# Pool-branch input projection moved onto the un-normalised activations, with the row scale applied on VectorE at PSUM evacuation and the pool split buffers re-placed

A Trainium2 kernel in raw Bass, reviewed for correctness before it was run.

## The reference

~~~python
import jax, jax.numpy as jnp
from jax import lax
import numpy as np
D_MODEL = 1024
BATCH = 1
SEQ = 512
DEPTH = 2
CHUNK = 64
Q_BLOCK = 128
PLE_DIM = 256
EPS = 1e-6
NEG_INF = -1e30
SGU_WIDTH = 512
SGU_GROUPS = 4
SGU_GROUP_DIM = SGU_WIDTH // SGU_GROUPS
SGU_BLOCK = 128
POOL_WINDOWS = (2, 4, 8, 16)
POOL_WIDTH = 512
POOL_GROUPS = len(POOL_WINDOWS)
POOL_GROUP_DIM = POOL_WIDTH // POOL_GROUPS
MLA_HEADS = 4
MLA_NOPE = 128
MLA_ROPE = 64
MLA_QK = MLA_NOPE + MLA_ROPE
MLA_V = 128
MLA_WIDTH = MLA_HEADS * MLA_V
MLA_Q_RANK = 256
MLA_KV_RANK = 128
ROPE_THETA = 10000.0
SB_HEADS = 4
SB_HEAD_DIM = 128
SB_WIDTH = SB_HEADS * SB_HEAD_DIM
N_BRANCH = 4
IN_SIZES = (SGU_WIDTH, SGU_WIDTH, SGU_WIDTH,
            POOL_WIDTH, POOL_WIDTH,
            MLA_Q_RANK, MLA_KV_RANK, MLA_ROPE, MLA_WIDTH,
            SB_WIDTH, SB_WIDTH, SB_WIDTH, SB_WIDTH,
            N_BRANCH * D_MODEL)
N_IN = sum(IN_SIZES)
kernel_name = 'hybrid_gated_parallel_streaming_block'
def rms_norm(x, g):
    xf = x.astype(jnp.float32)
    y = xf * lax.rsqrt(jnp.mean(xf * xf, axis=-1, keepdims=True) + EPS)
    return (y * g.astype(jnp.float32)).astype(x.dtype)
def layer_norm(x, g, b):
    xf = x.astype(jnp.float32)
    mu = jnp.mean(xf, axis=-1, keepdims=True)
    xc = xf - mu
    y = xc * lax.rsqrt(jnp.mean(xc * xc, axis=-1, keepdims=True) + EPS)
    return (y * g.astype(jnp.float32) + b.astype(jnp.float32)).astype(x.dtype)
def apply_rope(x, positions):
    half = x.shape[-1] // 2
    freqs = ROPE_THETA ** (-jnp.arange(half, dtype=jnp.float32) / half)
    ang = positions.astype(jnp.float32)[:, :, None] * freqs
    cos = jnp.cos(ang)[:, :, None, :]
    sin = jnp.sin(ang)[:, :, None, :]
    xf = x.astype(jnp.float32)
    x1, x2 = xf[..., :half], xf[..., half:]
    return jnp.concatenate([x1 * cos - x2 * sin, x2 * cos + x1 * sin], axis=-1).astype(x.dtype)
def sweep_query_blocks(block_fn, q):
    b, s, h, d = q.shape
    nb = s // Q_BLOCK
    qb = q.reshape(b, nb, Q_BLOCK, h, d).transpose(1, 0, 2, 3, 4)
    out = lax.map(block_fn, (qb, jnp.arange(nb)))
    return out.transpose(1, 0, 2, 3, 4).reshape(b, s, h, out.shape[-1])
def spatial_gating(u, v, ln_g, ln_b, w_s, b_s):
    b, s, _ = v.shape
    v = layer_norm(v, ln_g, ln_b)
    nb = s // SGU_BLOCK
    vb = v.reshape(b, nb, SGU_BLOCK, SGU_GROUPS, SGU_GROUP_DIM)
    pos_chunk = jnp.arange(SGU_BLOCK) // CHUNK
    mask = pos_chunk[None, :] <= pos_chunk[:, None]
    w = jnp.where(mask[None], w_s, jnp.zeros_like(w_s))
    mixed = jnp.einsum('gts,bnsgc->bntgc', w, vb) + b_s.T[None, None, :, :, None]
    return u * mixed.reshape(b, s, SGU_WIDTH)
def multiscale_pool(xb, w_pool, scale):
    b, s, _ = xb.shape
    xf = xb.astype(jnp.float32).reshape(b, s, POOL_GROUPS, POOL_GROUP_DIM)
    cs = jnp.cumsum(xf, axis=1)
    t = jnp.arange(s)
    pooled = []
    for g, win in enumerate(POOL_WINDOWS):
        csg = cs[:, :, g]
        lagged = jnp.pad(csg, ((0, 0), (win, 0), (0, 0)))[:, :s]
        count = jnp.minimum(t + 1, win).astype(jnp.float32)[None, :, None]
        pooled.append((csg - lagged) / count - xf[:, :, g])
    pooled = jnp.stack(pooled, axis=2)
    y = jnp.einsum('bsgc,gcd->bsgd', pooled, w_pool.astype(jnp.float32)).reshape(b, s, POOL_WIDTH)
    return (y * scale.astype(jnp.float32)).astype(xb.dtype)
def latent_attention(c_q, c_kv, c_kr, positions, cq_g, w_uq, ckv_g, w_ukv, qn_g, kn_g):
    b, s, _ = c_q.shape
    q = (rms_norm(c_q, cq_g) @ w_uq).reshape(b, s, MLA_HEADS, MLA_QK)
    kv = (rms_norm(c_kv, ckv_g) @ w_ukv).reshape(b, s, MLA_HEADS, MLA_NOPE + MLA_V)
    k_nope, v = kv[..., :MLA_NOPE], kv[..., MLA_NOPE:]
    k_rope = jnp.broadcast_to(c_kr[:, :, None, :], (b, s, MLA_HEADS, MLA_ROPE))
    k = jnp.concatenate([k_nope, k_rope], axis=-1)
    q = rms_norm(q, qn_g)
    k = rms_norm(k, kn_g)
    q = jnp.concatenate([q[..., :MLA_NOPE], apply_rope(q[..., MLA_NOPE:], positions)], axis=-1)
    k = jnp.concatenate([k[..., :MLA_NOPE], apply_rope(k[..., MLA_NOPE:], positions)], axis=-1)
    qf, kf, vf = q.astype(jnp.float32), k.astype(jnp.float32), v.astype(jnp.float32)
    key_chunk = jnp.arange(s) // CHUNK
    scale = MLA_QK ** -0.5
    def block(args):
        qi, i = args
        sc = jnp.einsum('bqhd,bkhd->bhqk', qi, kf) * scale
        q_chunk = (i * Q_BLOCK + jnp.arange(Q_BLOCK)) // CHUNK
        mask = key_chunk[None, :] <= q_chunk[:, None]
        w = jax.nn.softmax(jnp.where(mask, sc, NEG_INF), axis=-1)
        return jnp.einsum('bhqk,bkhd->bqhd', w, vf)
    o = sweep_query_blocks(block, qf)
    return o.reshape(b, s, MLA_WIDTH).astype(c_q.dtype)
def stick_breaking_attention(q, k, v):
    b, s, _ = q.shape
    qf = q.astype(jnp.float32).reshape(b, s, SB_HEADS, SB_HEAD_DIM)
    kf = k.astype(jnp.float32).reshape(b, s, SB_HEADS, SB_HEAD_DIM)
    vf = v.astype(jnp.float32).reshape(b, s, SB_HEADS, SB_HEAD_DIM)
    key_pos = jnp.arange(s)
    scale = SB_HEAD_DIM ** -0.5
    def block(args):
        qi, i = args
        z = jnp.einsum('bqhd,bkhd->bhqk', qi, kf) * scale
        q_pos = i * Q_BLOCK + jnp.arange(Q_BLOCK)
        strict = key_pos[None, :] < q_pos[:, None]
        log_keep = jnp.where(strict, jax.nn.log_sigmoid(-z), 0.0)
        after = lax.cumsum(log_keep, axis=3, reverse=True) - log_keep
        a = jnp.where(strict, jnp.exp(jax.nn.log_sigmoid(z) + after), 0.0)
        return jnp.einsum('bhqk,bkhd->bqhd', a, vf)
    o = sweep_query_blocks(block, qf)
    return o.reshape(b, s, SB_WIDTH).astype(q.dtype)
def setup_inputs(seed: int = 0) -> dict:
    key = jax.random.key(seed)
    ks = jax.random.split(key, 32)
    f32 = jnp.float32
    def nrm(k, shape, scale):
        return jax.random.normal(k, shape, f32) * scale
    def gain(k, shape):
        return 1.0 + 0.05 * jax.random.normal(k, shape, f32)
    x = jax.random.normal(ks[0], (BATCH, SEQ, D_MODEL), f32)
    p = jax.random.normal(ks[1], (DEPTH, BATCH, SEQ, PLE_DIM), f32)
    offsets = jax.random.randint(ks[2], (BATCH, 1), 0, 4096, dtype=jnp.int32)
    positions = (jnp.arange(SEQ, dtype=jnp.int32)[None, :] + offsets).astype(jnp.int32)
    return {
        'x': x,
        'p': p,
        'positions': positions,
        'norm_g': gain(ks[3], (DEPTH, D_MODEL)),
        'w_in': nrm(ks[4], (DEPTH, D_MODEL, N_IN), D_MODEL ** -0.5),
        'ln_v_g': gain(ks[5], (DEPTH, SGU_WIDTH)),
        'ln_v_b': nrm(ks[6], (DEPTH, SGU_WIDTH), 0.02),
        'sgu_w': nrm(ks[7], (DEPTH, SGU_GROUPS, SGU_BLOCK, SGU_BLOCK), SGU_BLOCK ** -0.5),
        'sgu_b': 1.0 + 0.1 * jax.random.normal(ks[8], (DEPTH, SGU_GROUPS, SGU_BLOCK), f32),
        'w_a_out': nrm(ks[9], (DEPTH, SGU_WIDTH, D_MODEL), SGU_WIDTH ** -0.5),
        'pool_w': nrm(ks[10], (DEPTH, POOL_GROUPS, POOL_GROUP_DIM, POOL_GROUP_DIM), POOL_GROUP_DIM ** -0.5),
        'pool_scale': 1.0 + 0.1 * jax.random.normal(ks[11], (DEPTH, POOL_WIDTH), f32),
        'w_b_out': nrm(ks[12], (DEPTH, POOL_WIDTH, D_MODEL), POOL_WIDTH ** -0.5),
        'cq_norm_g': gain(ks[13], (DEPTH, MLA_Q_RANK)),
        'w_uq': nrm(ks[14], (DEPTH, MLA_Q_RANK, MLA_HEADS * MLA_QK), MLA_Q_RANK ** -0.5),
        'ckv_norm_g': gain(ks[15], (DEPTH, MLA_KV_RANK)),
        'w_ukv': nrm(ks[16], (DEPTH, MLA_KV_RANK, MLA_HEADS * (MLA_NOPE + MLA_V)), MLA_KV_RANK ** -0.5),
        'q_norm_g': gain(ks[17], (DEPTH, MLA_QK)),
        'k_norm_g': gain(ks[18], (DEPTH, MLA_QK)),
        'w_c_out': nrm(ks[19], (DEPTH, MLA_WIDTH, D_MODEL), MLA_WIDTH ** -0.5),
        'w_d_out': nrm(ks[20], (DEPTH, SB_WIDTH, D_MODEL), SB_WIDTH ** -0.5),
        'w_o': nrm(ks[21], (DEPTH, D_MODEL, D_MODEL), D_MODEL ** -0.5),
        'w_ple': nrm(ks[22], (DEPTH, PLE_DIM, D_MODEL), PLE_DIM ** -0.5),
        'ple_norm_g': gain(ks[23], (DEPTH, D_MODEL)),
        'w_ple_gate': nrm(ks[24], (DEPTH, D_MODEL, D_MODEL), D_MODEL ** -0.5),
    }
def reference(x, p, positions, norm_g, w_in, ln_v_g, ln_v_b, sgu_w, sgu_b, w_a_out,
              pool_w, pool_scale, w_b_out, cq_norm_g, w_uq, ckv_norm_g, w_ukv,
              q_norm_g, k_norm_g, w_c_out, w_d_out, w_o, w_ple, ple_norm_g, w_ple_gate):
    b, s, d = x.shape
    split_at = [int(o) for o in np.cumsum(IN_SIZES)[:-1]]
    for i in range(DEPTH):
        h = rms_norm(x, norm_g[i])
        proj = h @ w_in[i]
        (a_u, a_v, a_z, b_x, b_z, c_q, c_kv, c_kr, c_z,
         d_q, d_k, d_v, d_z, gates) = jnp.split(proj, split_at, axis=-1)
        y_a = (spatial_gating(a_u, a_v, ln_v_g[i], ln_v_b[i], sgu_w[i], sgu_b[i])
               * jax.nn.silu(a_z)) @ w_a_out[i]
        y_b = (multiscale_pool(b_x, pool_w[i], pool_scale[i]) * jax.nn.silu(b_z)) @ w_b_out[i]
        y_c = (latent_attention(c_q, c_kv, c_kr, positions, cq_norm_g[i], w_uq[i],
                                ckv_norm_g[i], w_ukv[i], q_norm_g[i], k_norm_g[i])
               * jax.nn.silu(c_z)) @ w_c_out[i]
        y_d = (stick_breaking_attention(d_q, d_k, d_v) * jax.nn.silu(d_z)) @ w_d_out[i]
        g = jax.nn.sigmoid(gates).reshape(b, s, N_BRANCH, d)
        branches = jnp.stack([y_a, y_b, y_c, y_d], axis=2)
        merged = jnp.sum(g * branches, axis=2)
        x = x + merged @ w_o[i]
        e = p[i] @ w_ple[i]
        x = x + jax.nn.sigmoid(rms_norm(x, ple_norm_g[i]) @ w_ple_gate[i]) * e
    return x
_drawn_inputs = setup_inputs
def setup_inputs(seed=0):
    import zlib
    import numpy as np
    out = dict(_drawn_inputs(seed))
    spreads = {}
    factors = {'ln_v_g': 3.481,
     'ln_v_b': 8.0,
     'cq_norm_g': 8.0,
     'ckv_norm_g': 8.0,
     'q_norm_g': 8.0,
     'k_norm_g': 8.0,
     'ple_norm_g': 5.072}
    for name, (base, spread) in spreads.items():
        noise = np.random.default_rng([zlib.crc32(name.encode()), seed]).standard_normal(out[name].shape)
        drawn = base * np.exp(spread * noise) if base else spread * noise
        out[name] = __import__('jax').numpy.asarray(drawn.astype(out[name].dtype))
    for name, factor in factors.items():
        out[name] = (out[name] * factor).astype(out[name].dtype)
    return out
~~~

## The kernel before

This version passed the check below.

Parts that the change does not touch are left out, as marked.

~~~python
from contextlib import ExitStack
import numpy as np
import concourse.bass as bass
from concourse import mybir
F32 = mybir.dt.float32
F32R = mybir.dt.float32r
BF16 = mybir.dt.bfloat16
I32 = mybir.dt.int32
ALU = mybir.AluOpType
ACT = mybir.ActivationFunctionType
AXIS_X = mybir.AxisListType.X
P = 128
D_MODEL, SEQ, DEPTH = 1024, 512, 2
KD = D_MODEL // P
TB = SEQ // P
G = 4
PLE = 256
ROPE = 64
HALF = ROPE // 2
QK = P + ROPE
EPS = 1e-6
NEG = -1e30
Q_SCALE_C = QK ** -0.5
Q_SCALE_D = P ** -0.5
PAD = 16
WIN = PAD + SEQ
LAT = 448
PAIR = 2
A_U, A_V, A_Z, B_X, B_Z = 0, 512, 1024, 1536, 2048
C_Q, C_KV, C_KR, C_Z = 2560, 2816, 2944, 3008
D_Q, D_K, D_V, D_Z, GATES = 3520, 4032, 4544, 5056, 5568
SOURCES = 116
S_LAT, S_AV, S_AV3, S_BX, S_V, S_HEAD, S_BZ, S_CZ, S_M1, S_MIX, S_H2, S_M2, S_WO, S_PLE, S_GATE = (
    0, 4, 10, (7, 12, 16, 20), 8, 9, (11, 15, 19, 23), (14, 18, 22, 24), 25, 49, 50, 74, 98, 106, 108)
RING = 4
# ... lines 36 to 53 left out
ORDER = chunk_order()
ROWS_BY = "av2"
AT = {name: j for j, name in enumerate(ORDER)}
CHUNKS = len(ORDER)
# ... lines 58 to 63 left out
PC, PARAMS = columns(("norm", KD), ("ple", KD), ("pool", G), ("cq", 2), ("ckv", 1), ("qn", 1), ("qr", 1),
                     ("kn", 1), ("kr", 1))
CC, CONSTS = columns(("ident", P), ("ones", P), ("negtri", P), ("neg_i", P), ("mask_c", P), ("mask_d", P),
                     ("keep", 1), ("inv_edge", G * PAD), ("inv_win", G), ("freq", 1))
SM, SMALL = columns(("v", TB), ("eps_v", TB), ("root", TB), ("r", TB), ("lat_sum", 2 * TB), ("lat_root", 2 * TB),
# ... lines 69 to 71 left out
ROW_AT = {3: 0, 2: 512, 0: 896, 1: 1024}
COL_AT = {0: 0, 1: 512, 3: 896, 2: 1024}
TRI = 1280
BZ_BANKS, K_BANK = (7, 4, 6, 5), (6, 4)
MERGE_BANKS = (4, 5, 6, 0, 1, 2, 3, 7)
PIECES = ((0, 512), (512, 1024), (1024, TRI))
GROUPS = ((3,), (2, 0), (1,))
TWO_PI = (6.28125, 0.0019350051879882812, 3.019916050561733e-07)
PI_IN = 3.1415925
ROUND = 12582912.0
# ... lines 82 to 90 left out
def build(nc, x_in, p_in, pos_in, w_in, par_in, rows_in, const_in, out):
    ctx = ExitStack()
    with ctx:
        def sb(name, shape, dt=F32):
            return ctx.enter_context(nc.sbuf_tensor(name, shape, dt))
        K = 1024
        CH = 8 * P * 4
        ARENA = 85 * K
        WIDE = G * SEQ
        x = sb("x", [P, KD * SEQ])
        h_hi = sb("h_hi", [P, KD * SEQ], F32R)
        h_lo = sb("h_lo", [P, KD * SEQ], F32R)
        act_at = (nc.sbuf_base + 31) // 32 * 32
        sb("act", [P, 4 * WIDE])
        w_hi_t = [sb(f"w_hi{s}", [P, 8, P], F32R) for s in range(RING)]
        ident = sb("ident", [P, P])
        ones = sb("ones", [P, P])
        ones_r = sb("ones_r", [P, P], F32R)
        mask_d = sb("mask_d", [P, P])
        keep = sb("keep", [P, 1])
        edge = sb("edge", [P, G * PAD])
        cs_tok = sb("cs_tok", [P, TB, 2, HALF])
        gain_row = sb("gain_row", [P, 2, 2, HALF])
# ... lines 114 to 124 left out
        w_raw_t = [at(f"w_raw{s}", s * CH, [P, 8, P], F32, ring_at) for s in range(RING)]
        w_lo_t = [at(f"w_lo{s}", s * CH, [P, 8, P], F32R, ring_at) for s in range(RING)]
        def plan(start, stop, *items):
            made, o = [], start * K
# ... lines 129 to 135 left out
        pooled_t = at("pooled_t", 0, [P, WIDE], F32, act_at)
        sz_b = at("sz_b", 2 * WIDE * 4, [P, WIDE], F32, act_at)
        xb, trail_a, trail_b = plan(0, 13, ("xb", [G, WIN], F32), ("trail_a", [WIN], F32), ("trail_b", [WIN], F32))
        n_sq, n_acc, n_r = plan(24, 32, ("n_sq", [2, SEQ], F32), ("n_acc", [SEQ], F32), ("n_r", [SEQ], F32))
        n_hi, n_lo = plan(24, 28, ("n_hi", [SEQ], F32R), ("n_lo", [SEQ], F32R))
        cqn_hi, cqn_lo, ckvn_hi, ckvn_lo = plan(
            24, 36, ("cqn_hi", [2, SEQ], F32R), ("cqn_lo", [2, SEQ], F32R), ("ckvn_hi", [SEQ], F32R),
            ("ckvn_lo", [SEQ], F32R))
        vn_hi, vn_lo, rows, mix_off, ln_t = plan(
            36, 58, ("vn_hi", [TB, SEQ], F32R), ("vn_lo", [TB, SEQ], F32R), ("rows", [SEQ], F32),
            ("mix_off", [G, P], F32), ("ln_t", [P], F32))
        lat_t, krs, r_b, n_t, xh = plan(
            58, 79, ("lat_t", [TB, 3 * P], F32), ("krs", [TB, 2, HALF], F32), ("r_b", [SEQ], F32),
            ("n_t", [2, SEQ], F32), ("xh", [TB, SEQ], F32))
        (lat_sq,) = plan(71, 77, ("lat_sq", [TB, 3 * P], F32))
        hi_3, lo_3, hi_2 = plan(65, 71, *[(n, [SEQ], F32R) for n in ("pool_hi3", "pool_lo3", "pool_hi2")])
        lo_2, hi_1 = plan(79, 83, *[(n, [SEQ], F32R) for n in ("pool_lo2", "pool_hi1")])
        lo_1, hi_0, lo_0 = plan(58, 64, *[(n, [SEQ], F32R) for n in ("pool_lo1", "pool_hi0", "pool_lo0")])
        pool_hi, pool_lo = (hi_0, hi_1, hi_2, hi_3), (lo_0, lo_1, lo_2, lo_3)
        (krr,) = plan(83, 84, ("krr", [TB, 2, HALF], F32))
        pos_i, ang, turns, freq = plan(0, 7, ("pos_i", [SEQ], I32), ("ang", [SEQ], F32), ("turns", [SEQ], F32),
                                       ("freq", [G + 1], F32))
        (c_st,) = plan(16, 20, ("c_st", [CONSTS], F32))
        (cs_t,) = plan(22, 24, ("cs_t", [SEQ], F32))
        (merged,) = plan(0, 16, ("merged", [KD, SEQ], F32))
        (mix_t,) = plan(16, 24, ("mix_t", [G, SEQ], F32))
        kn_hi, kn_lo, qn_hi, qn_lo, kr_hi, kr_lo, qr_hi, qr_lo = plan(
            36, 60, *[(n, [PAIR, SEQ], F32R) for n in ("kn_hi", "kn_lo", "qn_hi", "qn_lo")],
            *[(n, [SEQ], F32R) for n in ("kr_hi", "kr_lo", "qr_hi", "qr_lo")])
        k_sq, q_sq = plan(36, 46, ("k_sq", [TB, PAIR, P], F32), ("q_sq", [TB, PAIR, QK], F32))
        k_tok, q_tok, k_rot, q_rot = plan(
            60, 72, ("k_tok", [TB, PAIR, P], F32), ("q_tok", [TB, PAIR, P], F32),
            ("k_rot", [TB, PAIR, 2, HALF], F32), ("q_rot", [TB, PAIR, 2, HALF], F32))
# ... lines 169 to 188 left out
        ps = ctx.enter_context(nc.psum_tensor("ps", [P, 8 * 512], F32))
# ... lines 190 to 193 left out
        def sem(name):
            return ctx.enter_context(nc.semaphore(name))
        def sems(names):
            return [sem(n) for n in names.split()]
        x_loaded = [sem(f"x_loaded{d}") for d in range(KD)]
        pos_loaded, par_loaded, const_loaded, rows_loaded, p_loaded, out_stored = sems(
            "pos_loaded par_loaded const_loaded rows_loaded p_loaded out_stored")
        first_hi_made, first_lo_made, last_half = sems("first_hi_made first_lo_made last_half")
        raw_loaded = [sem(f"raw_loaded{s}") for s in range(RING)]
        slot_done = [sem(f"slot_done{s}") for s in range(RING)]
        w_hi_made, w_lo_made, mix_lo_made, mix_hi_kept = sems("w_hi_made w_lo_made mix_lo_made mix_hi_kept")
        dve_step, act_step = sems("dve_step act_step")
        ones_made, consts_made, rope_args, rope_sines, cs_ready, cs_taken = sems(
            "ones_made consts_made rope_args rope_sines cs_ready cs_taken")
        hx_hi_made, hx_made, n_squared, n_summed, n_total, n_var, n_root, n_diag, rb_ready, rb_made = sems(
            "hx_hi_made hx_made n_squared n_summed n_total n_var n_root n_diag rb_ready rb_made")
        gain_diag, gain_ready, gain_taken, h_scaled, h_hi_made, h_made = sems(
            "gain_diag gain_ready gain_taken h_scaled h_hi_made h_made")
        lat_squared, lat_var, lat_root, lat_scaled, lat_taken, lat_ready, lat_hi_made, lat_made = sems(
            "lat_squared lat_var lat_root lat_scaled lat_taken lat_ready lat_hi_made lat_made")
        ln_var, ln_root, ln_taken, vn_hi_made, ln_made, wsum_ready, off_made = sems(
            "ln_var ln_root ln_taken vn_hi_made ln_made wsum_ready off_made")
        bx_copied, trail_made, v_ready, v_hi_made, v_made = sems("bx_copied trail_made v_ready v_hi_made v_made")
        pool_hi_made, pool_made, p_ready, pooled, bz_tanh, b_made, b_hi_made, act_b_made = sems(
            "pool_hi_made pool_made p_ready pooled bz_tanh b_made b_hi_made act_b_made")
        mix_ready, mix_taken, krr_made = sems("mix_ready mix_taken krr_made")
        k_ready, k_squared, q_squared, q_taken, qk_var, qk_root, k_made, q_rotated = sems(
            "k_ready k_squared q_squared q_taken qk_var qk_root k_made q_rotated")
        t_ready, t_hi_made, t_made = sems("t_ready t_hi_made t_made")
        s_ready, s_max, exp_made, p_made, pt_ready, pt_hi_made, pt_made, oc_ready, oc_gated, oc_hi_made, act_c_made = sems(
            "s_ready s_max exp_made p_made pt_ready pt_hi_made pt_made oc_ready oc_gated oc_hi_made act_c_made")
        gb_tanh, yb_ready, yb_taken, cz_tanh, cz_taken = sems("gb_tanh yb_ready yb_taken cz_tanh cz_taken")
        dv_hi_made, dv_made, dq_made, dk_hi_made, dk_made = sems("dv_hi_made dv_made dq_made dk_hi_made dk_made")
        z_ready, z_masked, z_log, past_made, a_exp, at_ready, a_made, a_split, od_ready, od_gated, od_hi_made, act_d_made = sems(
            "z_ready z_masked z_log past_made a_exp at_ready a_made a_split od_ready od_gated od_hi_made act_d_made")
        az_tanh, az_taken, a_gated, a_hi_made, act_a_made, dz_tanh, dz_taken = sems(
            "az_tanh az_taken a_gated a_hi_made act_a_made dz_tanh dz_taken")
        g_tanh, y_ready, y_taken, m_done = sems("g_tanh y_ready y_taken m_done")
        x_moved, ple_hx_made, o_squared, o_summed, o_split, o_total, o_root, o_inv, p_split = sems(
            "x_moved ple_hx_made o_squared o_summed o_split o_total o_root o_inv p_split")
        e_ready, e_taken, gate_scaled, gate_tanh, x_made = sems("e_ready e_taken gate_scaled gate_tanh x_made")
        block = ctx.enter_context(nc.Block())
        def col(l, name, i=0):
# ... lines 237 to 256 left out
        def gathered(l, name):
# ... lines 258 to 262 left out
            w = w_in[l * SOURCES:(l + 1) * SOURCES]
            whole = {"bx": lambda: S_BX[i], "bz": lambda: S_BZ[i], "cz": lambda: S_CZ[i], "gb": lambda: S_M1 + 3 * i,
                     "gc": lambda: S_M1 + 3 * i + 1, "ga": lambda: S_M2 + 3 * i, "gd": lambda: S_M2 + 3 * i + 1,
                     "yad": lambda: S_M2 + 3 * i + 2, "dq": lambda: S_H2 + 6 * i, "dk": lambda: S_H2 + 6 * i + 1,
# ... lines 267 to 379 left out
        def _(pe):
            def chunk(l, name):
                c = number(l, name)
                pe.wait_ge(*low_made(c))
                return w_hi_t[c % RING], w_lo_t[c % RING]
            def mm3(o, a_hi, a_lo, b_hi, b_lo, first=True, last=True, skip=False):
                pe.matmul(o, a_hi, b_hi, start=first, stop=False, skip_group_check=skip)
                pe.matmul(o, a_hi, b_lo, start=False, stop=False, skip_group_check=skip)
                return pe.matmul(o, a_lo, b_hi, start=False, stop=last, skip_group_check=skip)
            def project(l, name, b):
                w_hi, w_lo = chunk(l, name)
                for k in range(KD):
                    last = mm3(bank(b), w_hi[:, k, :], w_lo[:, k, :], tile(h_hi, k), tile(h_lo, k), k == 0,
                               k == KD - 1)
                last.then_inc(done(l, name), 1)
            def project_rows(l, name, i, hi, lo, b, n=SEQ, between=None):
                if number(l, name):
                    w_hi, w_lo = chunk(l, name)
                else:
                    w_hi, w_lo = w_hi_t[0], w_lo_t[0]
                v_hi = w_hi[:].rearrange("p (k s) c -> p k (s c)", k=2)
                v_lo = w_lo[:].rearrange("p (k s) c -> p k (s c)", k=2)
                for u in range(2):
                    k = 2 * i + u
# ... lines 404 to 412 left out
                    for t in range(TB):
                        s = slice(k * SEQ + t * P, k * SEQ + (t + 1) * P)
                        if l and k == 0 and name.startswith("lat"):
                            pe.wait_ge(x_moved, after((l - 1) * KD + 4 + t))
                        last = mm3(bank(b + t, n), hi[:, s], lo[:, s], v_hi[:, u, 0:n], v_lo[:, u, 0:n], k == 0,
                                   k == KD - 1)
                last.then_inc(done(l, name), 1)
# ... lines 420 to 443 left out
            def pool_product(l, g, b):
                w_hi, w_lo = w_hi_t[number(l, "vp") % RING], w_lo_t[number(l, "vp") % RING]
                pe.wait_ge(pool_made, after(l * G + 3 - g))
                last = mm3(bank(b), w_hi[:, G + g, :], w_lo[:, G + g, :], pool_hi[g][:], pool_lo[g][:])
                last.then_inc(done(l, "vp") if g == G - 1 else p_ready, 1)
            def front(l):
                hx_hi, hx_lo = act_hi, act_lo
                for i in range(4):
                    if i == 3 and l:
                        norm_sums(l)
                    project_rows(l, f"lat{i}", i, hx_hi, hx_lo, 0, LAT, norm_sums if i == 3 and l == 0 else None)
                pe.wait_ge(n_var, after(l))
                project_rows(l, "av0", 0, hx_hi, hx_lo, 4)
                project_rows(l, "av1", 1, hx_hi, hx_lo, 4)
                pe.wait_ge(n_diag, after(l))
                pe.wait_ge(lat_taken, after(l))
                pe.matmul(bank(0), ones_r[:], n_hi[:], start=True, stop=False)
                pe.matmul(bank(0), ones_r[:], n_lo[:], start=False, stop=True).then_inc(rb_ready, 1)
                project_rows(l, "av2", 2, hx_hi, hx_lo, 4)
                rope_rows(l)
                project_rows(l, "av3", 3, hx_hi, hx_lo, 4)
                pe.wait_ge(rb_made, after(l))
                pe.wait_ge(gain_taken, after(l))
                for i in (3, 2, 1, 0):
                    w_hi, w_lo = chunk(l, f"bx{i}")
                    for k in range(KD):
                        if i == 3:
                            pe.wait_ge(h_made, after(l * KD + k))
                        last = mm3(bank(i), w_hi[:, k, :], w_lo[:, k, :], tile(h_hi, k), tile(h_lo, k), k == 0,
                                   k == KD - 1)
                    last.then_inc(done(l, f"bx{i}"), 1)
                for u, part in enumerate((2, 0, 1)):
                    pe.wait_ge(ln_taken, after(l * TB + u))
                    for t in range(TB):
                        last = pe.transpose(ps[:, (4 + u) * 512 + t * P:(4 + u) * 512 + (t + 1) * P],
                                            lat_t[:, t, part * P:(part + 1) * P], ident[:])
                    last.then_inc(lat_ready, 1)
                pe.wait_ge(ln_taken, after(l * TB + 3))
                project(l, "bz0", 7)
                w_hi, w_lo = chunk(l, "vp")
                pe.wait_ge(lat_made, after(l * 3))
                for t in range(TB):
                    pe.wait_ge(bx_copied, after(l * G + 3 - t))
                    mm3(bank(t), tile(ckvn_hi, t, P), tile(ckvn_lo, t, P), w_hi[:, 0:G, :],
                        w_lo[:, 0:G, :]).then_inc(v_ready, 1)
                project(l, "bz1", 4)
                for g in range(G):
                    pe.wait_ge(v_made, after(l * TB + g))
                    pool_product(l, g, g)
                pe.wait_ge(lat_made, after(l * 3 + 2))
                project(l, "bz2", 6)
                w_hi, w_lo = chunk(l, "mix")
                pe.matmul(bank(5), ones_r[:], w_hi[:, 0:G, :], start=True, stop=False)
                pe.matmul(bank(5), ones_r[:], w_lo[:, 0:G, :], start=False, stop=True).then_inc(wsum_ready, 1)
                pe.wait_ge(ln_made, after(l * TB + TB - 1))
                for g in range(G):
                    pe.wait_ge(pooled, after(l * G + g))
                    for t in range(TB):
                        last = mm3(ps[:, g * 512 + t * P:g * 512 + (t + 1) * P], vn_hi[:, t, g * P:(g + 1) * P],
                                   vn_lo[:, t, g * P:(g + 1) * P], w_hi[:, g, :], w_lo[:, g, :])
                    last.then_inc(mix_ready if g < G - 1 else done(l, "mix"), 1)
                pe.wait_ge(off_made, after(l))
# ... lines 506 to 509 left out
            def branch_b(l, d, b, before, n):
# ... lines 511 to 514 left out
                for k in range(G):
                    if d == 0:
                        pe.wait_ge(act_b_made, after(l * G + k))
                    last = mm3(bank(b), w_hi_t[s][:, d % 2 * G + k, :], w_lo_t[s][:, d % 2 * G + k, :],
                               tile(act_hi, k), tile(act_lo, k), k == 0, k == G - 1)
                last.then_inc(done(l, f"yb{d // 2}") if d % 2 else yb_ready, 1)
            def scores(n):
                for h in range(PAIR):
                    for b in (3, 2, 0, 1):
                        s = 3 * h * 512 + ROW_AT[b]
                        keys = (b + 1) * P
                        mm3(ps[:, s:s + keys], qn_hi[:, h, b * P:keys], qn_lo[:, h, b * P:keys], kn_hi[:, h, 0:keys],
                            kn_lo[:, h, 0:keys], b != 0, False, True)
                for b in (3, 2, 0, 1):
# ... lines 529 to 546 left out
            def attend(n, head, b):
                pe.wait_ge(pt_made, after(n))
                at_ = (G + head) * SEQ
                for kb in range(TB):
                    c = slice(COL_AT[kb], COL_AT[kb] + SEQ - kb * P)
                    v = slice(at_ + kb * P, at_ + (kb + 1) * P)
                    last = mm3(ps[:, b * 512 + kb * P:(b + 1) * 512], act_hi[:, v], act_lo[:, v], pt_hi[:, c], pt_lo[:, c],
                               kb == 0, kb == TB - 1)
                last.then_inc(oc_ready, 1)
            def pair_c(l, p):
                d, head, n, lp = 4 * p, PAIR * p, l * G + PAIR * p, l * 2 + p
                w_hi, w_lo = chunk(l, f"kq{p}")
                q_hi = w_hi[:].rearrange("p k c -> p (k c)")
                q_lo = w_lo[:].rearrange("p k c -> p (k c)")
                k_at = slice(2 * PAIR * QK, 2 * PAIR * QK + PAIR * P)
                kb, fill = K_BANK[p], 10 - K_BANK[p]
                if p == 0:
                    pe.wait_ge(act_b_made, after(l * G + 2))
                for t in range(TB):
                    o = ps[:, kb * 512 + t * PAIR * P:kb * 512 + (t + 1) * PAIR * P]
                    last = mm3(o, tile(ckvn_hi, t, P), tile(ckvn_lo, t, P), q_hi[:, k_at], q_lo[:, k_at],
                               t % 2 == 0, True, True)
                last.then_inc(k_ready, 1)
# ... lines 570 to 779 left out
        def _(act):
            made = [0]
            def weights_up_to(l, name, ahead=0):
                stop = min(number(l, name) + ahead + 1, DEPTH * CHUNKS)
                for c in range(made[0], stop):
                    s, n = c % RING, width(ORDER[c % CHUNKS])
                    act.wait_ge(raw_loaded[s], loaded_at[c])
                    act.activation(w_hi_t[s][:, 0:n, :], w_raw_t[s][:, 0:n, :], ACT.Copy).then_inc(w_hi_made, 1)
                made[0] = max(made[0], stop)
            def gained(l, d):
                act.activation(tile(act_hi, d), tile(x, d), ACT.Copy, scale=col(l, "norm", d)).then_inc(hx_hi_made, 1)
                if l or d > 1:
                    act.wait_ge(n_summed, after(l * KD + d - 2))
# ... lines 793 to 797 left out
            for d in range(KD):
# ... lines 799 to 801 left out
                else:
                    act.activation(tile(act_hi, 0), tile(x, 0), ACT.Copy, scale=col(0, "norm", 0)).then_inc(hx_hi_made, 1)
                    act.wait_ge(raw_loaded[0], loaded_at[0])
                    act.activation(w_hi_t[0][:, 0:4, :], w_raw_t[0][:, 0:4, :], ACT.Copy).then_inc(first_hi_made, 1)
                    act.activation(w_hi_t[0][:, 4:8, :], w_raw_t[0][:, 4:8, :], ACT.Copy).then_inc(w_hi_made, 1)
                    made[0] = 1
                    act.activation(n_sq[:, 0, :], tile(x, 0), ACT.Square).then_inc(n_squared, 1)
                if d in (1, 3, 5):
                    weights_up_to(0, f"lat{d // 2 + 1}")
            def front(l):
# ... lines 812 to 832 left out
                act.wait_ge(rb_ready, after(l))
                act.activation(r_b[:], bank(0), ACT.Copy).then_inc(rb_made, 1)
                if l == 0:
                    act.wait_ge(rope_args, after(0))
                    act.activation(cs_t[:], turns[:], ACT.Sin).then_inc(act_step, 1)
                    act.wait_ge(act_step, 1)
                    act.activation(cs_t[HALF:ROPE, :], ang[HALF:ROPE, :], ACT.Sin).then_inc(rope_sines, 1)
                    act.wait_ge(rope_sines, after(0))
                for k in range(KD):
                    act.wait_ge(h_scaled, after(l * KD + k))
                    act.activation(tile(h_hi, k), n_t[:, k % 2, :], ACT.Copy).then_inc(h_hi_made, 1)
                    if k == 3:
                        act.wait_ge(*end_of(l, "av2"))
                        weights_up_to(l, "bx2")
                act.wait_ge(*end_of(l, "av3"))
                weights_up_to(l, "bx1")
                def copied(g):
                    act.wait_ge(*end_of(l, f"bx{g}"))
                    act.activation(xb[:, g, PAD:WIN], bank(g), ACT.Copy).then_inc(bx_copied, 1)
                def norm_high(t):
                    act.wait_ge(ln_taken, after(l * TB + t))
                    act.activation(vn_hi[:, t, :], xh[:, t, :], ACT.Copy).then_inc(vn_hi_made, 1)
                def pool_high(g):
                    act.wait_ge(trail_made, after(l * G + 3 - g))
                    act.activation(pool_hi[g][:], xb[:, g, PAD:WIN], ACT.Copy).then_inc(pool_hi_made, 1)
                def latents_high(u, o, gain):
                    act.wait_ge(lat_ready, after(l * 3 + u))
                    act.activation(o, bank(4 + u), ACT.Copy, scale=gain).then_inc(lat_hi_made, 1)
                copied(3)
                weights_up_to(l, "bx0")
                act.wait_ge(ln_var, after(l))
                act.activation(sm("ln_root"), sm("ln_root"), ACT.Sqrt).then_inc(ln_root, 1)
                copied(2)
                weights_up_to(l, "bz0")
                norm_high(0)
                norm_high(1)
                pool_high(3)
                copied(1)
                weights_up_to(l, "vp")
                norm_high(2)
                norm_high(3)
                pool_high(2)
                copied(0)
                weights_up_to(l, "bz1")
                latents_high(0, ckvn_hi[:], col(l, "ckv"))
                latents_high(1, cqn_hi[:, 0, :], col(l, "cq", 0))
                latents_high(2, cqn_hi[:, 1, :], col(l, "cq", 1))
                pool_high(1)
                def bz(g, b):
                    act.wait_ge(*end_of(l, f"bz{g}"))
                    act.activation(tile(sz_b, g), bank(b), ACT.Tanh, scale=0.5).then_inc(bz_tanh, 1)
                bz(0, 7)
                weights_up_to(l, "bz2")
                for t in range(TB):
                    act.wait_ge(v_ready, after(l * TB + t))
                    act.activation(by_head(act_hi[:, WIDE:2 * WIDE], t), bank(t).rearrange("p (h c) -> p h c", h=G),
                                   ACT.Copy).then_inc(v_hi_made, 1)
                pool_high(0)
                bz(1, 4)
                weights_up_to(l, "mix")
                for g in range(G):
                    if g < G - 1:
                        act.wait_ge(p_ready, after(l * (G - 1) + g))
                    else:
                        act.wait_ge(*end_of(l, "vp"))
                    act.activation(tile(pooled_t, g), bank(g), ACT.Copy, scale=sm("pool_gain", g)).then_inc(
                        pooled, 1)
                def b_high(g):
                    act.wait_ge(b_made, after(l * G + g))
                    act.activation(tile(act_hi, g), bank(BZ_BANKS[g]), ACT.Copy).then_inc(b_hi_made, 1)
                b_high(0)
                b_high(1)
# ... lines 905 to 927 left out
            def keys_high(n, h):
                act.wait_ge(pt_ready, after(n))
                sc = 3 * h * 512
                for a, b in PIECES:
                    act.activation(pt_hi[:, a:b], ps[:, sc + a:sc + b], ACT.Copy).then_inc(pt_hi_made, 1)
            def gate_c(l, head, b):
                act.wait_ge(*end_of(l, f"cz{head}"))
# ... lines 935 to 937 left out
            def out_high(n, head, b):
                act.wait_ge(oc_gated, after(n))
                act.activation(tile(act_hi, G + head), bank(b), ACT.Copy).then_inc(oc_hi_made, 1)
            def pair_c(l, p):
                d, head, n, lp = 4 * p, PAIR * p, l * G + PAIR * p, l * 2 + p
# ... lines 943 to 952 left out
                for t in range(TB):
                    last = act.activation(q_tok[:, t], bank(t, PAIR * QK).rearrange("p (h c) -> p h c", h=PAIR)[:, :, 0:P],
                                          ACT.Copy)
                last.then_inc(q_taken, 1)
                weights_up_to(l, kq, 3)
# ... lines 958 to 963 left out
                for b, (o, gain) in enumerate(((kn_hi[:, 0], "kn"), (kn_hi[:, 1], "kn"), (kr_hi[:], None),
                                               (qn_hi[:, 0], "qn"), (qr_hi[:], None), (qn_hi[:, 1], "qn"))):
                    act.wait_ge(t_ready, after(lp * 6 + b))
                    act.activation(o, bank(b), ACT.Copy, scale=col(l, gain) if gain else 1.0).then_inc(t_hi_made, 1)
                weights_up_to(l, kq, 6)
                gate_b(l, d + 2, 6)
# ... lines 970 to 982 left out
            def key_d(l, head):
                act.wait_ge(*end_of(l, f"dk{head}"))
                act.activation(dk_hi[:], bank(5), ACT.Copy).then_inc(dk_hi_made, 1)
                weights_up_to(l, f"dk{head}", 3)
            def gate(l, name, i, b):
# ... lines 988 to 992 left out
            def heads_d(l):
                for i in range(4):
                    act.wait_ge(*end_of(l, f"dv{i}"))
                    if i == 3:
                        for t in range(TB):
                            act.activation(by_head(d_hi[:], t), bank(t).rearrange("p (h c) -> p h c", h=G),
                                           ACT.Copy).then_inc(dv_hi_made, 1)
                    weights_up_to(l, f"dv{i}", 3)
                act.wait_ge(*end_of(l, "dq0"))
# ... lines 1002 to 1005 left out
                for head in range(G):
# ... lines 1007 to 1032 left out
                    act.wait_ge(a_gated, after(n))
                    act.activation(tile(act_hi, head), bank(6), ACT.Copy).then_inc(a_hi_made, 1)
                    if head < G - 1:
                        key_d(l, head + 1)
# ... lines 1037 to 1039 left out
                    for a, b in PIECES:
                        act.activation(s_hi[:, a:b], ps[:, a:b], ACT.Copy).then_inc(a_made, 1)
                    act.wait_ge(*end_of(l, f"dz{head}"))
                    if head:
# ... lines 1044 to 1049 left out
                    act.wait_ge(od_gated, after(n))
                    act.activation(tile(d_hi, head), bank(3), ACT.Copy).then_inc(od_hi_made, 1)
            def merge(l):
                uses, gates = 3, l * 3 * KD + 2
# ... lines 1054 to 1068 left out
            def tail(l):
# ... lines 1070 to 1076 left out
                for d in range(KD):
                    if d % 4 == 3:
                        act.wait_ge(*end_of(l, f"ple{d // 4}"))
                    else:
                        act.wait_ge(e_ready, after(l * (KD - 2) + d - d // 4))
                    act.activation(e[:, d, :], bank(4 + d % 2), ACT.Copy).then_inc(e_taken, 1)
                    if d % 4 == 3:
                        weights_up_to(l, f"ple{d // 4}", 3)
# ... lines 1085 to 1109 left out
        def _(dve):
# ... lines 1111 to 1179 left out
            def front(l):
# ... lines 1181 to 1218 left out
                for k in range(KD + 1):
                    if k < KD:
                        if k > 1:
                            dve.wait_ge(h_made, after(l * KD + k - 2))
                        dve.scalar_tensor_tensor(n_t[:, k % 2, :], tile(x, k), col(l, "norm", k), r_b[:], ALU.mult,
                                                 ALU.mult).then_inc(h_scaled, 1)
                    if k:
                        dve.wait_ge(h_hi_made, after(l * KD + k - 1))
                        low(tile(h_lo, k - 1), n_t[:, (k - 1) % 2, :], tile(h_hi, k - 1)).then_inc(h_made, 1)
                    if k == 3:
                        if l == 0:
# ... lines 1230 to 1235 left out
                            gain_taken, 1)
                dve.wait_ge(*end_of(l, "av3"))
                for t in range(TB):
                    last = dve.bn_stats(sm("bn", 6 * t, 6), bank(4 + t))
                settle(last)
                for t in range(TB):
                    last = dve.bn_aggr(sm("mv", 2 * t, 2), sm("bn", 6 * t, 6))
                settle(last)
                mv = sm("mv").rearrange("p (t u) -> p t u", u=2)
                dve.tensor_tensor(sm("ln_root"), mv[:, :, 1], sm("eps_v"), ALU.add).then_inc(ln_var, 1)
                dve.wait_ge(ln_root, after(l))
                settle(dve.reciprocal(sm("ln_inv"), sm("ln_root")))
                for t in range(TB):
                    dve.tensor_scalar(xh[:, t, :], bank(4 + t), sm("mv", 2 * t), sm("ln_inv", t), ALU.subtract,
                                      ALU.mult).then_inc(ln_taken, 1)
                def trail(g):
                    w, cur = 2 << g, xb[:, g, :]
                    dve.wait_ge(bx_copied, after(l * G + 3 - g))
                    for s in range(g + 1):
                        o, a, shift = (trail_a, trail_b)[s % 2], PAD - (w - (2 << s)), 1 << s
                        settle(dve.tensor_tensor(o[:, a:WIN], cur[:, a:WIN], cur[:, a - shift:WIN - shift], ALU.add))
                        cur = o
                    settle(dve.tensor_tensor(cur[:, PAD:2 * PAD], cur[:, PAD:2 * PAD], tile(edge, g, PAD), ALU.mult))
                    dve.scalar_tensor_tensor(xb[:, g, PAD:WIN], cur[:, PAD:WIN], 1.0 / w, xb[:, g, PAD:WIN], ALU.mult,
                                             ALU.subtract).then_inc(trail_made, 1)
                    dve.wait_ge(trail_made, after(l * G + 3 - g))
                def pool_split(g):
                    dve.wait_ge(pool_hi_made, after(l * G + 3 - g))
                    low(pool_lo[g][:], xb[:, g, PAD:WIN], pool_hi[g][:]).then_inc(pool_made, 1)
                def norm_low(t):
                    dve.wait_ge(vn_hi_made, after(l * TB + t))
                    low(vn_lo[:, t, :], xh[:, t, :], vn_hi[:, t, :]).then_inc(ln_made, 1)
                def latents_low(u, o, h, gain):
                    dve.wait_ge(lat_hi_made, after(l * 3 + u))
                    gained_low(o, bank(4 + u), gain, h).then_inc(lat_made, 1)
                settle(dve.memset(xb[:, :, 0:PAD], 0.0))
                trail(3)
                trail(2)
                pool_split(3)
                norm_low(0)
                norm_low(1)
                latents_low(0, ckvn_lo[:], ckvn_hi[:], col(l, "ckv"))
                trail(1)
                latents_low(1, cqn_lo[:, 0, :], cqn_hi[:, 0, :], col(l, "cq", 0))
                latents_low(2, cqn_lo[:, 1, :], cqn_hi[:, 1, :], col(l, "cq", 1))
                pool_split(2)
                trail(0)
                def rope_tables():
                    dve.wait_ge(h_made, after(l * KD + KD - 1))
                    cos = cs_tok[:, :, 0, :]
                    sin = cs_tok[:, :, 1, :]
                    full, part = [P, TB, 2, HALF], [P, TB, HALF]
                    dve.tensor_tensor(q_cos[:], over(cos, full, 2), over(gain_row[:, 0], full, 1), ALU.mult)
                    dve.tensor_tensor(q_sin[:, :, 0, :], sin, over(gain_row[:, 0, 0], part, 1), ALU.mult)
                    dve.scalar_tensor_tensor(q_sin[:, :, 1, :], sin, -1.0, over(gain_row[:, 0, 1], part, 1), ALU.mult,
                                             ALU.mult)
                    settle(dve.tensor_tensor(krs[:], krs[:], over(gain_row[:, 1], full, 1), ALU.mult))
# ... lines 1293 to 1308 left out
                for t in range(TB):
                    dve.wait_ge(v_hi_made, after(l * TB + t))
                    low(by_head(act_lo[:, WIDE:2 * WIDE], t), bank(t).rearrange("p (h c) -> p h c", h=G),
                        by_head(act_hi[:, WIDE:2 * WIDE], t)).then_inc(v_made, 1)
                pool_split(1)
                pool_split(0)
# ... lines 1315 to 1528 left out
            def tail(l):
                n0 = l * KD
                for d in range(KD):
# ... lines 1532 to 1534 left out
                    settle(dve.tensor_scalar(tile(h_hi, d), tile(x, d), col(l, "ple", d), None, ALU.mult))
                    gained_low(tile(h_lo, d), tile(x, d), col(l, "ple", d), tile(h_hi, d)).then_inc(ple_hx_made, 1)
                    dve.wait_ge(o_squared, after(n0 + d))
                    if d == 0:
# ... lines 1539 to 1634 left out
def constants():
# ... lines 1636 to 1640 left out
    parts = dict(
# ... lines 1642 to 1644 left out
        inv_edge=np.tile((1.0 / np.minimum(t[None, :] + 1, win[:, None])).reshape(1, -1), (P, 1)),
        inv_win=np.tile(1.0 / win[None, :], (P, 1)),
        freq=np.concatenate([freq, freq, np.zeros(P - ROPE, np.float32)])[:, None])
    return np.concatenate([np.asarray(parts[k], np.float32) for k in CC], 1)
def kernel(**inputs):
# ... lines 1650 to 1670 left out
    aps = [nc.dram_tensor(k, v.shape, mybir.dt.from_np(v.dtype), kind="ExternalInput").ap() for k, v in arrays.items()]
    out = nc.dram_tensor("out_x", (P, KD * SEQ), F32, kind="ExternalOutput").ap()
# ... lines 1673 to 1677 left out
~~~

## The change

The pool projection `bx` used to wait for the normalised activations `h_hi`/`h_lo`. It now multiplies the gained but un-normalised `hx_hi`/`hx_lo`, which TensorE already holds for the `lat` and `av` projections, so it can start while VectorE and ScalarE are still making `h`. The per-token factor commutes with the contraction, so VectorE multiplies by `r_b` while moving each bank into `xb`, replacing ScalarE's plain copy. `r_b` therefore has to live longer, and the pool hi/lo buffers are rearranged so that only the last one written reuses its bytes.

~~~diff
--- before.py
+++ after.py
@@ -147,11 +147,12 @@
         lat_t, krs, r_b, n_t, xh = plan(
             58, 79, ("lat_t", [TB, 3 * P], F32), ("krs", [TB, 2, HALF], F32), ("r_b", [SEQ], F32),
             ("n_t", [2, SEQ], F32), ("xh", [TB, SEQ], F32))
         (lat_sq,) = plan(71, 77, ("lat_sq", [TB, 3 * P], F32))
-        hi_3, lo_3, hi_2 = plan(65, 71, *[(n, [SEQ], F32R) for n in ("pool_hi3", "pool_lo3", "pool_hi2")])
-        lo_2, hi_1 = plan(79, 83, *[(n, [SEQ], F32R) for n in ("pool_lo2", "pool_hi1")])
-        lo_1, hi_0, lo_0 = plan(58, 64, *[(n, [SEQ], F32R) for n in ("pool_lo1", "pool_hi0", "pool_lo0")])
+        hi_3, lo_3 = plan(67, 71, *[(n, [SEQ], F32R) for n in ("pool_hi3", "pool_lo3")])
+        hi_2, lo_2 = plan(79, 83, *[(n, [SEQ], F32R) for n in ("pool_hi2", "pool_lo2")])
+        hi_1, lo_1, hi_0 = plan(58, 64, *[(n, [SEQ], F32R) for n in ("pool_hi1", "pool_lo1", "pool_hi0")])
+        (lo_0,) = plan(65, 67, ("pool_lo0", [SEQ], F32R))
         pool_hi, pool_lo = (hi_0, hi_1, hi_2, hi_3), (lo_0, lo_1, lo_2, lo_3)
         (krr,) = plan(83, 84, ("krr", [TB, 2, HALF], F32))
         pos_i, ang, turns, freq = plan(0, 7, ("pos_i", [SEQ], I32), ("ang", [SEQ], F32), ("turns", [SEQ], F32),
                                        ("freq", [G + 1], F32))
@@ -212,9 +213,9 @@
         lat_squared, lat_var, lat_root, lat_scaled, lat_taken, lat_ready, lat_hi_made, lat_made = sems(
             "lat_squared lat_var lat_root lat_scaled lat_taken lat_ready lat_hi_made lat_made")
         ln_var, ln_root, ln_taken, vn_hi_made, ln_made, wsum_ready, off_made = sems(
             "ln_var ln_root ln_taken vn_hi_made ln_made wsum_ready off_made")
-        bx_copied, trail_made, v_ready, v_hi_made, v_made = sems("bx_copied trail_made v_ready v_hi_made v_made")
+        bx_scaled, trail_made, v_ready, v_hi_made, v_made = sems("bx_scaled trail_made v_ready v_hi_made v_made")
         pool_hi_made, pool_made, p_ready, pooled, bz_tanh, b_made, b_hi_made, act_b_made = sems(
             "pool_hi_made pool_made p_ready pooled bz_tanh b_made b_hi_made act_b_made")
         mix_ready, mix_taken, krr_made = sems("mix_ready mix_taken krr_made")
         k_ready, k_squared, q_squared, q_taken, qk_var, qk_root, k_made, q_rotated = sems(
@@ -466,11 +467,9 @@
                 pe.wait_ge(gain_taken, after(l))
                 for i in (3, 2, 1, 0):
                     w_hi, w_lo = chunk(l, f"bx{i}")
                     for k in range(KD):
-                        if i == 3:
-                            pe.wait_ge(h_made, after(l * KD + k))
-                        last = mm3(bank(i), w_hi[:, k, :], w_lo[:, k, :], tile(h_hi, k), tile(h_lo, k), k == 0,
+                        last = mm3(bank(i), w_hi[:, k, :], w_lo[:, k, :], tile(hx_hi, k), tile(hx_lo, k), k == 0,
                                    k == KD - 1)
                     last.then_inc(done(l, f"bx{i}"), 1)
                 for u, part in enumerate((2, 0, 1)):
                     pe.wait_ge(ln_taken, after(l * TB + u))
@@ -478,13 +477,14 @@
                         last = pe.transpose(ps[:, (4 + u) * 512 + t * P:(4 + u) * 512 + (t + 1) * P],
                                             lat_t[:, t, part * P:(part + 1) * P], ident[:])
                     last.then_inc(lat_ready, 1)
                 pe.wait_ge(ln_taken, after(l * TB + 3))
+                pe.wait_ge(h_made, after(l * KD + KD - 1))
                 project(l, "bz0", 7)
                 w_hi, w_lo = chunk(l, "vp")
                 pe.wait_ge(lat_made, after(l * 3))
                 for t in range(TB):
-                    pe.wait_ge(bx_copied, after(l * G + 3 - t))
+                    pe.wait_ge(bx_scaled, after(l * G + 3 - t))
                     mm3(bank(t), tile(ckvn_hi, t, P), tile(ckvn_lo, t, P), w_hi[:, 0:G, :],
                         w_lo[:, 0:G, :]).then_inc(v_ready, 1)
                 project(l, "bz1", 4)
                 for g in range(G):
@@ -845,11 +845,8 @@
                         act.wait_ge(*end_of(l, "av2"))
                         weights_up_to(l, "bx2")
                 act.wait_ge(*end_of(l, "av3"))
                 weights_up_to(l, "bx1")
-                def copied(g):
-                    act.wait_ge(*end_of(l, f"bx{g}"))
-                    act.activation(xb[:, g, PAD:WIN], bank(g), ACT.Copy).then_inc(bx_copied, 1)
                 def norm_high(t):
                     act.wait_ge(ln_taken, after(l * TB + t))
                     act.activation(vn_hi[:, t, :], xh[:, t, :], ACT.Copy).then_inc(vn_hi_made, 1)
                 def pool_high(g):
@@ -857,23 +854,23 @@
                     act.activation(pool_hi[g][:], xb[:, g, PAD:WIN], ACT.Copy).then_inc(pool_hi_made, 1)
                 def latents_high(u, o, gain):
                     act.wait_ge(lat_ready, after(l * 3 + u))
                     act.activation(o, bank(4 + u), ACT.Copy, scale=gain).then_inc(lat_hi_made, 1)
-                copied(3)
+                act.wait_ge(*end_of(l, "bx3"))
                 weights_up_to(l, "bx0")
                 act.wait_ge(ln_var, after(l))
                 act.activation(sm("ln_root"), sm("ln_root"), ACT.Sqrt).then_inc(ln_root, 1)
-                copied(2)
+                act.wait_ge(*end_of(l, "bx2"))
                 weights_up_to(l, "bz0")
                 norm_high(0)
                 norm_high(1)
                 pool_high(3)
-                copied(1)
+                act.wait_ge(*end_of(l, "bx1"))
                 weights_up_to(l, "vp")
                 norm_high(2)
                 norm_high(3)
                 pool_high(2)
-                copied(0)
+                act.wait_ge(*end_of(l, "bx0"))
                 weights_up_to(l, "bz1")
                 latents_high(0, ckvn_hi[:], col(l, "ckv"))
                 latents_high(1, cqn_hi[:, 0, :], col(l, "cq", 0))
                 latents_high(2, cqn_hi[:, 1, :], col(l, "cq", 1))
@@ -1247,11 +1244,14 @@
                 settle(dve.reciprocal(sm("ln_inv"), sm("ln_root")))
                 for t in range(TB):
                     dve.tensor_scalar(xh[:, t, :], bank(4 + t), sm("mv", 2 * t), sm("ln_inv", t), ALU.subtract,
                                       ALU.mult).then_inc(ln_taken, 1)
+                def scaled(g):
+                    dve.wait_ge(*end_of(l, f"bx{g}"))
+                    dve.tensor_tensor(xb[:, g, PAD:WIN], bank(g), r_b[:], ALU.mult).then_inc(bx_scaled, 1)
                 def trail(g):
                     w, cur = 2 << g, xb[:, g, :]
-                    dve.wait_ge(bx_copied, after(l * G + 3 - g))
+                    dve.wait_ge(bx_scaled, after(l * G + 3 - g))
                     for s in range(g + 1):
                         o, a, shift = (trail_a, trail_b)[s % 2], PAD - (w - (2 << s)), 1 << s
                         settle(dve.tensor_tensor(o[:, a:WIN], cur[:, a:WIN], cur[:, a - shift:WIN - shift], ALU.add))
                         cur = o
@@ -1268,13 +1268,17 @@
                 def latents_low(u, o, h, gain):
                     dve.wait_ge(lat_hi_made, after(l * 3 + u))
                     gained_low(o, bank(4 + u), gain, h).then_inc(lat_made, 1)
                 settle(dve.memset(xb[:, :, 0:PAD], 0.0))
+                scaled(3)
                 trail(3)
+                scaled(2)
                 trail(2)
                 pool_split(3)
                 norm_low(0)
                 norm_low(1)
+                scaled(1)
+                scaled(0)
                 latents_low(0, ckvn_lo[:], ckvn_hi[:], col(l, "ckv"))
                 trail(1)
                 latents_low(1, cqn_lo[:, 0, :], cqn_hi[:, 0, :], col(l, "cq", 0))
                 latents_low(2, cqn_lo[:, 1, :], cqn_hi[:, 1, :], col(l, "cq", 1))
~~~

## The check

The check is the build for the chip, then a run in the instruction-level simulator with its race detector on. The run must end, and the outputs must be finite and agree with the reference within bounds. The ways it can end:

A. it passes
B. a data race: two accesses to the same memory (SBUF, PSUM or DRAM) that nothing orders, a PSUM bank conflict among them
C. a semaphore race: a wait that different increments can meet, or an increment or clear that is not ordered with a wait and can change what the wait sees
D. deadlock or hang: instructions wait on each other for ever, whether the build finds the cycle, the simulator stops, or the run times out
E. NaN or inf turns up in an output or on the way
F. wrong values: finite, but they differ from the reference by more than the check allows
G. a read of memory that was never written or still holds another tile's data, or an access out of bounds
H. the build refuses the kernel: no space, an operand or instruction that the hardware rules do not allow, or a check of the builder such as low-precision accumulation
I. the chip stops the program with an error

## The review, before the run

**Numerics.** The old operand was x·norm·r. `hx` is x·norm, split hi/lo, and `bank(g)` is [channel, token]. `r_b` holds one value per token on every partition, so `tensor_tensor(xb[:, g, PAD:WIN], bank(g), r_b[:], ALU.mult)` restores the same projection. All operands are [128, 512], with one PSUM input and an SBUF fp32 output.

**`hx` lifetime (act region).** PE now reads `act_hi`/`act_lo` until bx0 ends, where it used to stop at av3.
- `sz_b` is written after bz0 ends.
- V goes into `act_hi[:, WIDE:]` after `v_ready`, and its low part after `v_hi_made`.
- `pooled_t` is written after `p_ready` or the end of `vp`.

All of these follow bx0 in PE order. The visible ScalarE and VectorE writes between av3 and the end of bx0 never go to act.

**`h` readiness.** bz0 is now the first reader, behind `pe.wait_ge(h_made, after(l * KD + KD - 1))`, which covers all eight tiles.

**Ordering lost from bx3.** "End of bx3" no longer implies `h_made`. `pool_high(3)` writes 67–69K, which is `n_t[0]`. It waits for `trail_made`, which VectorE raises after its last `low(...)` on `n_t`, and VectorE had already waited for every `h_hi_made`. The existing `settle(last)` after four `bn_stats` relies on the same in-order completion. Bank reuse by bx is still guarded by `rb_made` and `gain_taken`. The latter closes VectorE's k == 3 block, so that block's PSUM reads come before it.

**Arena, in K.** lat_t 58–64, krs 64–65, r_b 65–67, n_t 67–71, xh 71–79.
- hi_3/lo_3 at 67–71: dead `n_t`, as above.
- hi_2/lo_2 at 79–83: the same bytes that lo_2/hi_1 held. hi_2 is written somewhat earlier, by ScalarE after it has waited for bx1, so earlier PE work is finished.
- hi_1 at 58–60, over `lat_t`: ScalarE writes it in `pool_high(1)`, after `latents_high(2)` waited for the third `lat_ready`. All transposes have then read `lat_t`.
- lo_1 at 60–62 and hi_0 at 62–64: written later still, after the V evacuation.
- lo_0 at 65–67, over `r_b`: VectorE writes it in `pool_split(0)`, long after its own `scaled(0)`, the last reader.

krs is untouched, and every plan fits its range exactly. The union of bytes is the old one, so later phases meet the same last reader, the pool products.

**`xb`.** In layer 0 it overlays `ang` and `turns`. ScalarE's Sin reads come before its `h_hi` copies, and VectorE has waited for those. The pad memset is settled first. `trail` waits for its own `bx_scaled` before reading.

**Counts.** `bx_scaled` rises 3, 2, 1, 0, four per layer. `trail(g)` needs 4l+4−g. V in `bank(0)` needs 4l+4, exactly `scaled(0)`, so no bank is overwritten before it is read. The `pool_hi_made` and `pool_made` orders are unchanged.

**PSUM.** VectorE reads bank g only after `end_of(l, f"bx{g}")`, while PE works in another bank. ScalarE no longer reads these banks in this interval.

**Deadlock.** bx needs only weights, `hx`, `rb_made` and `gain_taken`. ScalarE keeps its four bx waits, so weight conversion stays three chunks ahead. `scaled(1)` and `scaled(0)` sit before `latents_low(0)`, but bx1 and bx0 come before PE's transposes and need none of VectorE's later work. Of the trails, `latents_high(0)` needs only `trail(3)` and `trail(2)`, both already issued. `pool_high(1)` waits for `trail(1)`, which needs `latents_low(0)`, whose high part ScalarE issued earlier. No cycle results.

**Least trusted place.** The longer life of `hx` deserves the least trust. av3 reads only tiles 6 and 7, so an unseen scratch buffer in tiles 0–5 would once have been legal after av2. Nothing shown places one there. A leftover use of `bx_copied` in unseen lines would also fail, but all the shown uses were converted.

A 87%, B 6%, C 1%, D 2%, E 0.5%, F 2%, G 0.5%, H 1%, I 0%.

Forecast: A

## The result

The version passed the check. It also gave the right result on a Trainium2 chip.

## An earlier try

An earlier version of this change failed with a data race:

~~~text
RaceCondition: Single-core race (core 0)
READ(r_b_80) without proper synchronization with prior op WRITE(pool_hi3_84) which is Activation instruction #60, but this READ is only synchronized with Activation instructions through #56.
Prior Instruction I-8589 : ACT Activation wait:S[trail_made]>=1 out=[dt.float32r@pool_hi3_84_set:[[512, 128], [1, 512]]] in=[dt.float32@xb_61_set+1600:[[2112, 128], [1, 512]], 0, 1, 0] func=ActivationFunctionType.Copy  update:S[pool_hi_made]++1
Current Instruction I-10302 : DVE TensorTensor wait:S[slot_done1]>=3 out=[dt.float32@xb_61_set+1072:[[2112, 128], [1, 512]]] in=[dt.float32@ps_set+1024:[[4096, 128], [1, 512]], dt.float32@r_b_80_set:[[512, 128], [1, 512]]] op=AluOpType.mult  update:S[bx_scaled]++1
~~~

From that version to this one:

~~~diff
--- before.py
+++ after.py
@@ -142,21 +142,22 @@
             24, 36, ("cqn_hi", [2, SEQ], F32R), ("cqn_lo", [2, SEQ], F32R), ("ckvn_hi", [SEQ], F32R),
             ("ckvn_lo", [SEQ], F32R))
         vn_hi, vn_lo, rows, mix_off, ln_t = plan(
             36, 58, ("vn_hi", [TB, SEQ], F32R), ("vn_lo", [TB, SEQ], F32R), ("rows", [SEQ], F32),
             ("mix_off", [G, P], F32), ("ln_t", [P], F32))
         lat_t, krs, r_b, n_t, xh = plan(
             58, 79, ("lat_t", [TB, 3 * P], F32), ("krs", [TB, 2, HALF], F32), ("r_b", [SEQ], F32),
             ("n_t", [2, SEQ], F32), ("xh", [TB, SEQ], F32))
         (lat_sq,) = plan(71, 77, ("lat_sq", [TB, 3 * P], F32))
-        hi_3, lo_3, hi_2 = plan(65, 71, *[(n, [SEQ], F32R) for n in ("pool_hi3", "pool_lo3", "pool_hi2")])
-        lo_2, hi_1 = plan(79, 83, *[(n, [SEQ], F32R) for n in ("pool_lo2", "pool_hi1")])
-        lo_1, hi_0, lo_0 = plan(58, 64, *[(n, [SEQ], F32R) for n in ("pool_lo1", "pool_hi0", "pool_lo0")])
+        hi_3, lo_3 = plan(67, 71, *[(n, [SEQ], F32R) for n in ("pool_hi3", "pool_lo3")])
+        hi_2, lo_2 = plan(79, 83, *[(n, [SEQ], F32R) for n in ("pool_hi2", "pool_lo2")])
+        hi_1, lo_1, hi_0 = plan(58, 64, *[(n, [SEQ], F32R) for n in ("pool_hi1", "pool_lo1", "pool_hi0")])
+        (lo_0,) = plan(65, 67, ("pool_lo0", [SEQ], F32R))
         pool_hi, pool_lo = (hi_0, hi_1, hi_2, hi_3), (lo_0, lo_1, lo_2, lo_3)
         (krr,) = plan(83, 84, ("krr", [TB, 2, HALF], F32))
         pos_i, ang, turns, freq = plan(0, 7, ("pos_i", [SEQ], I32), ("ang", [SEQ], F32), ("turns", [SEQ], F32),
                                        ("freq", [G + 1], F32))
         (c_st,) = plan(16, 20, ("c_st", [CONSTS], F32))
         (cs_t,) = plan(22, 24, ("cs_t", [SEQ], F32))
         (merged,) = plan(0, 16, ("merged", [KD, SEQ], F32))
         (mix_t,) = plan(16, 24, ("mix_t", [G, SEQ], F32))
         kn_hi, kn_lo, qn_hi, qn_lo, kr_hi, kr_lo, qr_hi, qr_lo = plan(
~~~

## Why

**Life of `r_b`, decided by the earlier try.** Moving the token scale to evacuation makes `scaled(3)`, `scaled(2)`, `scaled(1)` and `scaled(0)` read `r_b`, where the last readers shown in `front` used to be the `h` scalings.

The earlier try still had `hi_3` first in `plan(65, 71, ...)`, so it lay on 65–67K, the bytes of `r_b`. On VectorE the order is `scaled(3)`, `trail(3)`, `scaled(2)`. On ScalarE, the one wait in `pool_high(3)` is for the `trail_made` that `trail(3)` raises, and none of the waits shown before it needs `scaled(2)`. It could therefore overwrite `r_b` before or during `scaled(2)`.

The report names that pair. The write reads `xb_61_set+1600`, and 3·528+16 = 1600 is group 3. The read writes `xb_61_set+1072` from `ps_set+1024`, and 2·528+16 = 1072 is group 2 in bank 2. The race is a real one: the overwritten bytes would have scaled the pool input. What values that gives is not run.

The only change from that try to this version is the placement, and this version passes. `(lo_0,) = plan(65, 67, ("pool_lo0", [SEQ], F32R))` puts on `r_b` a buffer that VectorE itself writes in `pool_split(0)`. Before that, `trail(0)` waits on `bx_scaled` for `after(l * G + 3 - g)`. With g = 0 that is the fourth increment of the layer, the one raised by `scaled(0)`, the last reader.

**A near slip (not run).** `hi_2` on those bytes would race in the same way. The one wait in `pool_high(2)` is for `trail(2)`, none of the waits shown before it needs `scaled(1)`, and `scaled(1)` and `scaled(0)` come after `trail(2)`. `hi_1` or `hi_0` would not race with `r_b`, since `trail(1)` and `trail(0)` come after `scaled(0)`.

**`hi_3`/`lo_3` on `n_t` (67–71K).** The end of bx3 no longer implies `h_made`. The write by `pool_high(3)` is held by `trail_made`, and on VectorE `trail(3)` follows the last `low(...)` that reads `n_t`. ScalarE's own reads of `n_t` are covered by the same wait, since VectorE had waited for every `h_hi_made` before `trail(3)`.

**`hi_1` on `lat_t` (58–60K).** `pool_high(1)` stands after `latents_high(2)`, whose `lat_ready` wait covers the third and last group of transposes.

**First reader of `h`.** bz0 now needs all of `h_hi` and `h_lo`. `pe.wait_ge(h_made, after(l * KD + KD - 1))` stands before `project(l, "bz0", 7)`. It states the dependency but is not the sole hold: on VectorE every `low(...)` into `h_lo`, each behind its `h_hi_made` wait, stands before the `ln_taken` increments that PE awaits on the line above.

**Life of `hx`.** The shown next writers of the act region follow bx0: `sz_b` waits for bz0, the V copies wait for `v_ready`, and `pooled_t` waits for `p_ready` or, for its last group, the end of `vp`.

**PSUM.** `scaled(g)` waits for `end_of(l, f"bx{g}")`. The V product into `bank(t)` waits for `bx_scaled` at 4l+4−t, which `scaled(t)` raises, so no bank is overwritten before it is read.

**Numerics.** Each token's factor is constant over the contracted channels. Applying `r_b` after the contraction is therefore the same value up to rounding, and the check accepted it.

**Not settled.** Of the two layouts, only the move of `hi_3` off `r_b` is tied to a tool report. Whether the other moves were each necessary was not tried. Neither the gain in time nor the margins of the values are shown.

## On a chip

The result states that this version was right on a Trainium2 chip, which closes the question of values for that run only. The PSUM page of the Trainium skill says the hardware does not arbitrate two engines on one bank and quadrant. Here the code's waits before each evacuation and each V product keep the changed bx accesses apart; the chip's timing is not shown.

## The review in hindsight

The forecast of A was right. The deciding step was placing each buffer in K and asking who writes over `r_b`: "VectorE writes it in `pool_split(0)`, long after its own `scaled(0)`, the last reader." The earlier try fails at exactly that place, with `hi_3` there instead of `lo_0`. The check on `n_t` was also the right one, because it replaced the lost implication from bx3 with `trail_made`.

There is one real weakness. Naming the life of `hx` as the least trusted place was no fault: it rested on lines left out, the review had checked `r_b` soundly, and the earlier failure was not in view. But the review argued "The union of bytes is the old one, so later phases meet the same last reader, the pool products." Byte by byte this is loose. Bytes 69–71K now hold `lo_3`, read by the last pool product, where they held `hi_2`, read by the one before. Bytes 65–67K move from the last product to the first. The claim needs later writers that wait for all the products, and an equal union does not show that.

## What to carry to other kernels

When a factor moves from an operand to the evacuation of the product, list the new last reader of that factor and every buffer that shares its bytes. For each new tenant of a shared arena slot, check that its first write is ordered after the last read of the old tenant on every engine that reads it; a wait for the first of several evacuations does not show that. When a wait is removed from one reader, look for later code that relied on what that wait implied, and put the wait before the next true reader.
